# A change to a kernel

A Trainium2 kernel in Tile. Each change is traced through the code before it is run; then its result is given, and at the end why.

## The inputs

From the reference program:

~~~python
D_MODEL = 1024
BATCH = 1
SEQ = 256
DEPTH = 2
GRID_W = 64
CTX_LEN = 256
MLSTM_HEADS = 4
MLSTM_HEAD_DIM = D_MODEL // MLSTM_HEADS
D_MLSTM = MLSTM_HEADS * MLSTM_HEAD_DIM
MLSTM_CHUNK = 64
QK_CONV = 5
N_GATES = 2 * 2 * MLSTM_HEADS
FOURIER_GROUPS = 4
D_FOURIER = D_MODEL
FOURIER_GROUP_DIM = D_FOURIER // FOURIER_GROUPS
D_CONV = D_MODEL
DW_KERNEL = 31
D_FF = 2816
N_BRANCH = 3
D_BRANCH = D_MODEL
ALPHA = (2 * DEPTH) ** 0.25
BETA = (8 * DEPTH) ** -0.25
LN_EPS = 1e-5
IN_SIZES = (D_MLSTM, D_MLSTM, D_MLSTM, N_GATES, D_MLSTM, D_FOURIER, D_CONV, D_CONV, N_BRANCH * D_MODEL)
N_IN = sum(IN_SIZES)
N_QKVG = 3 * D_MLSTM + N_GATES
kernel_name = "hybrid_mlstm_fnet_conformer_prefix_dit"
_drawn_inputs = setup_inputs
def setup_inputs(seed: int = 0) -> dict:
    key = jax.random.key(seed)
    ks = jax.random.split(key, 24)
    nrm = lambda k, s: jax.random.normal(k, s, dtype=jnp.float32)
    i_bias = 0.1 * nrm(ks[10], (DEPTH, 2, 1, MLSTM_HEADS))
    f_bias = jnp.linspace(3.0, 6.0, MLSTM_HEADS, dtype=jnp.float32) + 0.1 * nrm(ks[11], (DEPTH, 2, 1, MLSTM_HEADS))
    return {
        "x": nrm(ks[0], (BATCH, SEQ, D_MODEL)),
        "c": nrm(ks[1], (BATCH, D_MODEL)),
        "ctx": nrm(ks[2], (BATCH, CTX_LEN, D_MODEL)),
        "c_ctx": nrm(ks[3], (D_MODEL,)),
        "w_ada": nrm(ks[4], (DEPTH, D_MODEL, 9 * D_MODEL)) * (0.5 * D_MODEL ** -0.5),
        "b_ada": 0.02 * nrm(ks[5], (DEPTH, 9 * D_MODEL)),
        "ln_g": 1.0 + 0.02 * nrm(ks[6], (DEPTH, 3, D_MODEL)),
        "ln_b": 0.02 * nrm(ks[7], (DEPTH, 3, D_MODEL)),
        "ffn_w1": nrm(ks[8], (DEPTH, 2, D_MODEL, D_FF)) * D_MODEL ** -0.5,
        "ffn_w3": nrm(ks[9], (DEPTH, 2, D_MODEL, D_FF)) * D_MODEL ** -0.5,
        "ffn_w2": nrm(ks[12], (DEPTH, 2, D_FF, D_MODEL)) * (D_FF ** -0.5 * BETA),
        "w_in": nrm(ks[13], (DEPTH, D_MODEL, N_IN)) * D_MODEL ** -0.5,
        "b_gates": jnp.concatenate([i_bias, f_bias], axis=2).reshape(DEPTH, N_GATES),
        "qk_conv_w": nrm(ks[14], (DEPTH, QK_CONV, 2 * D_MLSTM)) * QK_CONV ** -0.5,
        "mh_norm_g": 1.0 + 0.02 * nrm(ks[15], (DEPTH, D_MLSTM)),
        "dw_w": nrm(ks[16], (DEPTH, DW_KERNEL, D_CONV)) * DW_KERNEL ** -0.5,
        "dw_b": 0.02 * nrm(ks[17], (DEPTH, D_CONV)),
        "conv_norm_g": 1.0 + 0.02 * nrm(ks[18], (DEPTH, D_CONV)),
        "conv_norm_b": 0.02 * nrm(ks[19], (DEPTH, D_CONV)),
        "w_branch": nrm(ks[20], (DEPTH, N_BRANCH, D_BRANCH, D_MODEL)) * D_BRANCH ** -0.5,
        "w_out": nrm(ks[21], (DEPTH, D_MODEL, D_MODEL)) * (D_MODEL ** -0.5 * BETA),
    }
def setup_inputs(seed=0):
    import zlib
    import numpy as np
    out = dict(_drawn_inputs(seed))
    spreads = {}
    factors = {'ctx': 2.706,
     'c_ctx': 3.442,
     'b_ada': 5.534,
     'mh_norm_g': 49.999,
     'dw_b': 8.0,
     'conv_norm_g': 38.649,
     'conv_norm_b': 36.773}
    for name, (base, spread) in spreads.items():
        noise = np.random.default_rng([zlib.crc32(name.encode()), seed]).standard_normal(out[name].shape)
        drawn = base * np.exp(spread * noise) if base else spread * noise
        out[name] = jnp.asarray(drawn.astype(out[name].dtype))
    for name, factor in factors.items():
        out[name] = (out[name] * factor).astype(out[name].dtype)
    return out
~~~

## The kernel

This version passes the check below. Parts that the changes do not touch are left out, as marked.

~~~python
import math
from contextlib import ExitStack
import numpy as np
import concourse.bass as bass
from concourse import mybir
F32 = mybir.dt.float32
F32R = mybir.dt.float32r
AF = mybir.ActivationFunctionType
ALU = mybir.AluOpType
PSUM = bass.MemoryType.PSUM
L = 2
P = 128
D = 1024
KT = 8
TX = 256
NH = 4
DH = 256
FF = 2816
FT = 22
GROUPS = [range(0, 6), range(6, 14), range(14, 22)]
QKC = 5
DWC = 31
ALPHA = (2 * L) ** 0.25
EPS = 1e-5
GRID_W = 64
C_ADA = 0
C_LNG = 72
C_LNB = 96
C_QK = 120
C_MH = 200
C_DW = 208
C_DWB = 456
C_CNG = 464
C_CNB = 472
C_BG = 480
NPC = 481
T_Q, T_K, T_O, T_F, T_CV, T_CG, T_MG = 0, 8, 16, 24, 32, 40, 48
NST = 72
XR = slice(0, TX)
CR = slice(TX, 2 * TX)
def hybrid_kernel(tc, x, ctx, pos, cc, wada, pcol, w1, w3, w2a, w2b, wst, wv, wg, wbr, wout, dfc, dft, idn, lnrow, out):
    nc = tc.nc
    es = ExitStack()
    cst = es.enter_context(tc.tile_pool(name="cst", bufs=1))
    wp = es.enter_context(tc.tile_pool(name="wp", bufs=4))
    sp = es.enter_context(tc.tile_pool(name="sp", bufs=1))
    sm = es.enter_context(tc.tile_pool(name="sm", bufs=1))
    mmp = es.enter_context(tc.tile_pool(name="mmp", bufs=4, space=PSUM))
    atp = es.enter_context(tc.tile_pool(name="atp", bufs=4, space=PSUM))
    drp = es.enter_context(tc.tile_pool(name="drp", bufs=1, space=bass.MemoryType.DRAM))
    cnt = [0]
    def nm(s):
        cnt[0] += 1
        return f"{s}_{cnt[0]}"
    def slot(name, w=512, dt=F32):
        return sp.tile([P, 516], dt, tag="S", bufs=NS, name=nm(name))[:, :w]
    def pair(name, T):
        if T <= 256:
            t = slot(name, 512, F32R)
            return t[:, 0:T], t[:, 256:256 + T]
        return slot(name + "H", T, F32R), slot(name + "L", T, F32R)
    def aslot(name, w=512, dt=F32):
        return sp.tile([P, 516], dt, tag="A", bufs=NA, name=nm(name))[:, :w]
    def apair(name, T):
        if T <= 256:
            t = aslot(name, 512, F32R)
            return t[:, 0:T], t[:, 256:256 + T]
        return aslot(name + "H", T, F32R), aslot(name + "L", T, F32R)
    def own(name, bufs, w=512, full=512):
        return sp.tile([P, full], F32, tag=name, bufs=bufs, name=nm(name))[:, :w]
    def small(name, w, bufs=1):
        return sm.tile([P, w], F32, tag=name, bufs=bufs, name=nm(name))
    def bank(pool, name):
        return pool.tile([P, 512], F32, tag="ps", name=nm(name))
    act = nc.scalar.activation
    V = nc.vector
    PE = nc.tensor
    ident = cst.tile([P, P], F32, name="ident")
    nc.sync.dma_start(out=ident, in_=idn)
    sc = cst.tile([P, KT, 32], F32, name="sc")
    cct = cst.tile([P, KT, 2], F32, name="cct")
    nc.sync.dma_start(out=cct, in_=cc)
    pc = cst.tile([P, L, NPC], F32, name="pc")
    pw = aslot("pw", 272).rearrange("p (k c) -> p k c", k=4)
    onem = cst.tile([P, P], F32, name="onem")
    nc.gpsimd.memset(onem, 1.0 / D)
    ones = cst.tile([P, TX], F32, name="ones")
    nc.gpsimd.memset(ones, 1.0)
    mhalf = cst.tile([P, 8], F32, name="mhalf")
    nc.gpsimd.memset(mhalf, -0.5)
    nc.gpsimd.memset(sc, 0.0)
    act(sc[:, :, 0:2], cct, AF.Silu)
    pick = cst.tile([P, 2, 32], F32, name="pick")
    nc.gpsimd.memset(pick, 0.0)
    for s in range(2):
        nc.gpsimd.memset(pick[:, s, s:s + 1], 1.0)
    RT = cst.tile([P, 512], F32, name="RT")
    RM = cst.tile([P, 512], F32, name="RM")
    RMh = cst.tile([P, 512], F32R, name="RMh")
    RMl = cst.tile([P, 512], F32R, name="RMl")
    identr = cst.tile([P, P], F32R, name="identr")
    V.tensor_copy(identr, ident)
    me = cst.tile([P, 2], F32, name="me")
    nc.gpsimd.memset(RT, 0.0)
    nc.gpsimd.memset(RM, 0.0)
    nc.gpsimd.memset(me, 0.0)
    ada = [cst.tile([P, 9, 2, KT], F32, name=f"ada{l}") for l in range(L)]
    mod = [cst.tile([P, 3, 2, 2, KT], F32, name=f"mod{l}") for l in range(L)]
    lng = cst.tile([P, L, 2, 24], F32, name="lng")
    qkw = cst.tile([P, L, 80], F32, name="qkw")
    dww = cst.tile([P, L, 256], F32, name="dww")
    mhg = cst.tile([P, L, KT], F32, name="mhg")
    def col(l, c):
        return pc[:, l, c:c + 1]
    def prep_params():
        for l in range(L):
            V.tensor_scalar(lng[:, l, 0, :], pc[:, l, C_LNG:C_LNG + 24], ALPHA, None, op0=ALU.mult)
            V.tensor_scalar(lng[:, l, 1, :], pc[:, l, C_LNB:C_LNB + 24], ALPHA, None, op0=ALU.mult)
            V.tensor_copy(qkw[:, l, 0:40], pc[:, l, C_QK:C_QK + 40])
            V.tensor_scalar(qkw[:, l, 40:80], pc[:, l, C_QK + 40:C_QK + 80], DH ** -0.5, None, op0=ALU.mult)
            V.tensor_scalar(dww[:, l, 0:248], pc[:, l, C_DW:C_DW + 248], 0.5, None, op0=ALU.mult)
            V.tensor_scalar(mhg[:, l, :], pc[:, l, C_MH:C_MH + 8], 0.5, None, op0=ALU.mult)
    queue = []
    busy = [False]
    def bg(n):
        if busy[0]:
            return
        busy[0] = True
        while n > 0 and queue:
            try:
                next(queue[0])
                n -= 1
            except StopIteration:
                queue.pop(0)
        busy[0] = False
    def flush():
        while queue:
            bg(1)
    rate = [0.0]
    debt = [0.0]
    def tick():
        debt[0] += rate[0]
        n = int(debt[0])
        debt[0] -= n
        bg(n)
    def wchunk(src, w=1024):
        tick()
        with tc.high_priority(offset=PRE):
            raw = wp.tile([P, 1024], F32, tag="raw", bufs=NR, name=nm("raw"))[:, :w]
            nc.sync.dma_start(out=raw, in_=src)
            hi = wp.tile([P, 1024], F32R, tag="hi", bufs=NW, name=nm("whi"))[:, :w]
            lo = wp.tile([P, 1024], F32R, tag="lo", bufs=NW, name=nm("wlo"))[:, :w]
            act(hi, raw, AF.Copy)
            V.tensor_tensor(lo, raw, hi.bitcast(F32), op=ALU.subtract)
        return hi, lo
    def split_into(h, l, src):
        act(h, src, AF.Copy)
        V.tensor_tensor(l, src, h.bitcast(F32), op=ALU.subtract)
    def mm3(ps, W, X, ks, cs, first=True, last=True):
        n = len(ks)
        for i, kt in enumerate(ks):
            wh = W[0][:, i * P:(i + 1) * P]
            wl = W[1][:, i * P:(i + 1) * P]
            xh, xl = X[kt][0][:, cs], X[kt][1][:, cs]
            PE.matmul(ps, wh, xh, start=first and i == 0, stop=False)
            PE.matmul(ps, wh, xl, start=False, stop=False)
            PE.matmul(ps, wl, xh, start=False, stop=last and i == n - 1)
    def proj(tiles, X, nk, T, halves):
        parts = [XR, CR] if halves and T == 512 else [slice(0, T)]
        for r in parts:
            for ps, W, *x_only in tiles:
                if r == XR or not any(x_only):
                    mm3(ps[:, r], W, X, range(nk), r)
    def streams(T):
        return [(0, XR)] if T == TX else [(0, XR), (1, CR)]
    def ada_job(l, v):
        ss = range(1 if l == L - 1 and v > 4 else 2)
        for half in range(2):
            accs = [own("acc", 2) for _ in ss]
            for kt in range(0, KT, 2):
                raw = wp.tile([P, 1024], F32, tag="raw", bufs=NR, name=nm("araw"))
                nc.sync.dma_start(out=raw.rearrange("p (k c) -> p k c", k=2),
                                  in_=wada[l, kt * P:(kt + 2) * P, v * D + 512 * half:v * D + 512 * half + 512]
                                  .rearrange("(k p) c -> p k c", k=2))
                for k in range(2):
                    w = raw[:, 512 * k:512 * k + 512]
                    for s in ss:
                        c = sc[:, kt + k, s:s + 1]
                        if kt + k == 0:
                            V.tensor_scalar(accs[s], w, c, None, op0=ALU.mult)
                        else:
                            V.scalar_tensor_tensor(accs[s], w, c, accs[s], op0=ALU.mult, op1=ALU.add)
                yield
            ps = bank(atp, "adaps")
            for s in ss:
                for j in range(4):
                    PE.matmul(ps[32 * j:32 * j + 32, 0:P], pick[:, s, :], accs[s][:, j * P:(j + 1) * P],
                              start=s == 0, stop=s == ss[-1])
            rows = own("adar", 1, P, P)
            act(rows, ps[:, 0:P], AF.Copy)
            pt = bank(atp, "adat")
            PE.transpose(pt[:, 0:P], rows, ident)
            view = pt[:, 0:P].rearrange("p (j q) -> p j q", j=4)
# ... lines 204 to 208 left out
        if kind == 2 and sub != 1:
            V.tensor_scalar(ada[l][:, v, 0:len(ss), :], ada[l][:, v, 0:len(ss), :], 0.5, None, op0=ALU.mult)
        if kind == 1:
            for s in ss:
                sh, scl = ada[l][:, v - 1, s, :], ada[l][:, v, s, :]
                A, B = mod[l][:, sub, 0, s, :], mod[l][:, sub, 1, s, :]
# ... lines 215 to 223 left out
    def need(l, *vs):
        while any((l, v) not in ready_ada for v in vs):
            bg(1)
    def modcol(l, sub, which, s, dt):
        need(l, 3 * sub, 3 * sub + 1)
        return mod[l][:, sub, which, s, dt:dt + 1]
    def gatecol(l, sub, s, dt):
        need(l, 3 * sub + 2)
        return ada[l][:, 3 * sub + 2, s, dt:dt + 1]
    class Norm:
        def __init__(self):
            self.acc = {}
            self.rest = {0: [], 1: []}
        def add(self, s, y, late=False):
            if late:
                q = own("sq", 2, 256, 256)
                act(q, y, AF.Square)
                self.rest[s].append((y[:, 0:P], y[:, P:2 * P], q[:, 0:P], q[:, P:2 * P]))
                return
            if s not in self.acc:
# ... lines 244 to 251 left out
            V.tensor_tensor(a[:, 256:512], a[:, 256:512], q, op=ALU.add)
        def token_stats(self, s, pool=atp, center=None):
            ps = bank(pool, "lnps")
            for j in range(4):
# ... lines 256 to 263 left out
            rr = small("lnrr", 4, 2)
            nc.gpsimd.tensor_tensor(rr[:, 0:2], red, mhalf[:, 0:2], op=ALU.pow)
            if center:
                center(st)
# ... lines 268 to 270 left out
        def stats(self, s):
            rr = self.token_stats(s)
            pb = bank(atp, "lnb")
            for j in range(4):
                PE.matmul(pb[:, j * P:(j + 1) * P], rr[:, j:j + 1].to_broadcast([P, P]), ident, start=True, stop=True)
            bc = own("lnbc", 2)
            act(bc, pb, AF.Copy)
            return bc
    def norm_tile(bc, y):
        V.tensor_tensor(y, y, bc[:, 0:256], op=ALU.mult)
        V.tensor_tensor(y, y, bc[:, 256:512], op=ALU.add)
    def new_operand(T):
        return [pair("op", T) for _ in range(KT)]
    def modulate(src, U, dt, l, sub, s, r):
        u = own("u", 3, 256, 256)
        act(u, src, AF.Identity, scale=modcol(l, sub, 0, s, dt), bias=modcol(l, sub, 1, s, dt))
        split_into(U[dt][0][:, r], U[dt][1][:, r], u)
    def ln_close(bc, s, r, ys, nxt, U):
        for dt in range(KT):
            y = ys[dt][:, r]
            norm_tile(bc, y)
            modulate(y, U, dt, nxt[0], nxt[1], s, r)
    later = []
    def rescale(ys, l, j):
        for dt in range(KT):
            y = ys[dt]
            act(y, y, AF.Identity, scale=lng[:, l, 0, 8 * j + dt:8 * j + dt + 1],
                bias=lng[:, l, 1, 8 * j + dt:8 * j + dt + 1])
    def run_later():
        while later:
            later.pop(0)()
    class Output:
        def __init__(self):
            self.rows = []
            for n in range(4):
                t = aslot("lnrow")
                nc.sync.dma_start(out=t, in_=lnrow[:, n, :])
                self.rows.append(t)
            self.ps = [[bank(atp, "outps") for _ in range(2)] for _ in range(2)]
        def add(self, dt, y, g):
            c = dt % 4 * P
            yg = own("u", 3, 256, 256)
            act(yg, y, AF.Copy, scale=g)
            for tt in range(2):
                PE.transpose(self.ps[dt // 4][tt][:, c:c + P], yg[:, tt * P:(tt + 1) * P], ident)
        def finish(self, N):
            cent = {}
            def center(st):
                nm_ = small("nmean", 2)
                V.tensor_scalar(nm_, st[:, 0:2], -1.0, None, op0=ALU.mult)
                for hf in range(2):
                    for tt in range(2):
                        cent[hf, tt] = o = aslot("outs")
                        V.scalar_tensor_tensor(o, self.rows[hf], nm_[:, tt:tt + 1], self.ps[hf][tt],
                                               op0=ALU.mult, op1=ALU.add)
# ... lines 326 to 331 left out
    def residual(ps, ys, dt, l, sub, s, r, psr):
        V.scalar_tensor_tensor(ys[dt][:, r], ps[:, psr], gatecol(l, sub, s, dt), ys[dt][:, r],
                               op0=ALU.mult, op1=ALU.add)
    def closing(ys, l, sub, T, get_chunk, X, ks, nxt):
        N = Norm()
        O = Output() if nxt is None else None
        tail = TAIL if T == 512 else 0
        U = None
        for dt in range(KT - tail):
            ps = bank(mmp, "clo")
            mm3(ps[:, 0:T], get_chunk(dt), X, ks, slice(0, T))
            for s, r in streams(T):
                residual(ps, ys, dt, l, sub, s, r, r)
                N.add(s, ys[dt][:, r], T == TX and dt == KT - 1)
            if O and dt:
                O.add(dt - 1, ys[dt - 1], col(l, C_LNG + 8 * sub + dt - 1))
        bcs = {}
        if tail:
            W = {dt: get_chunk(dt) for dt in range(KT - tail, KT)}
            for s, r in streams(T):
                for dt in range(KT - tail, KT):
                    ps = bank(mmp, "clo")
                    mm3(ps[:, 0:256], W[dt], X, ks, r)
                    residual(ps, ys, dt, l, sub, s, r, slice(0, 256))
                    N.add(s, ys[dt][:, r], s == 0 and dt == KT - 1)
                bcs[s] = N.stats(s)
        if O:
            O.add(KT - 1, ys[KT - 1], col(l, C_LNG + 8 * sub + KT - 1))
            O.finish(N)
            return None
        U = new_operand(T)
        for s, r in streams(T):
            ln_close(bcs[s] if s in bcs else N.stats(s), s, r, ys, nxt, U)
        later.append(lambda y=ys: rescale(y, l, sub))
        return U
    def ffn(l, i, X, ys, T, nxt):
        sub = 2 * i
        G = {}
        def gated(fts, halves=False):
            tiles = []
            for ft in fts:
                for n, w in enumerate((w1, w3)):
                    W = ready[ft][n] if ft in ready else wchunk(w[l, i, ft])
                    tiles.append((bank(mmp, "ffps"), W))
                ready.pop(ft, None)
            proj(tiles, X, KT, T, halves)
            for n, ft in enumerate(fts):
                p1, p3 = tiles[2 * n][0], tiles[2 * n + 1][0]
                sg = aslot("sg", T)
                act(sg, p1[:, 0:T], AF.Silu)
                V.tensor_tensor(sg, p3[:, 0:T], sg, op=ALU.mult)
                G[ft] = pair("g", T) if T == TX else (aslot("gh", T, F32R), slot("gl", T, F32R))
                split_into(G[ft][0], G[ft][1], sg)
        gated([0, 1], not ready)
        run_later()
        for ft in range(2, 7):
            gated([ft])
        for gi, grp in enumerate(GROUPS):
            def chunk(dt):
                if gi == 0:
                    return wchunk(w2a[l, i, dt], 768)
                return wchunk(w2b[l, i, gi - 1, dt])
            if gi == 2:
                flush()
                U = closing(ys, l, sub, T, chunk, G, list(grp), nxt)
                break
            for dt in range(KT):
                ps = bank(mmp, "w2ps")
                mm3(ps[:, 0:T], chunk(dt), G, list(grp), slice(0, T))
                for s, r in streams(T):
                    residual(ps, ys, dt, l, sub, s, r, r)
            for ft in grp:
                del G[ft]
            for ft in range(grp[-1] + 2, min(grp[-1] + 10, FT)):
                gated([ft])
        return U
    def conv_taps(dst, src, wcols, n, T):
        dv = dst.rearrange("p (s t) -> p s t", t=TX)
        sv = src.rearrange("p (s t) -> p s t", t=TX)
        for j in range(n):
            o = j - n // 2
            if o == 0:
                continue
            a, b = max(0, -o), TX - max(0, o)
            V.scalar_tensor_tensor(dv[:, :, a:b], sv[:, :, a + o:b + o], wcols[:, j:j + 1], dv[:, :, a:b],
                                   op0=ALU.mult, op1=ALU.add)
            yield
    def mixer(l, X, ys, nxt):
        TQ = 512 if l == 0 else TX
        last = l == L - 1
        hs = drp.tile([KT, P, TQ], F32, name=f"hs{l}")
        cs = drp.tile([KT, P, TQ], F32, name=f"cs{l}")
        pg = bank(mmp, "gps")
        first = [(pg, wchunk(wg[l]))]
        early = {}
        for t in (T_K, T_K + 1, T_Q):
            early[t] = bank(atp, "qk")
            first.append((early[t], wchunk(wst[l, t]), t == T_Q and last))
        proj(first, X, KT, 512, True)
        (restore,) = later
        del later[:]
        for dt in range(KT):
            nc.sync.dma_start(out=hs[dt], in_=ys[dt][:, 0:TQ])
        gs = aslot("gs")
        act(gs, pg, AF.Identity, bias=col(l, C_BG))
# ... lines 437 to 440 left out
        act(lf, lf, AF.Ln, bias=ones[:, 0:1])
        V.tensor_scalar(mn, gs, 0.0, None, op0=ALU.min)
        V.tensor_tensor(lf, mn, lf, op=ALU.subtract)
        RF = aslot("RF")
        for s, r in ((1, CR), (0, XR)):
            for d in range(2):
                q = 64 * d
                def rev(ap):
                    return ap[:, ::-1] if d else ap
                V.tensor_tensor_scan(rev(RF[q:q + 4, r]), ones[q + 32:q + 36, :], rev(lf[q + 32:q + 36, r]), 0.0,
                                     op0=ALU.mult, op1=ALU.add)
                V.tensor_tensor(RT[q:q + 4, r], gs[q:q + 4, r], RF[q:q + 4, r], op=ALU.subtract)
                V.tensor_tensor_scan(rev(RM[q:q + 4, r]), rev(RT[q:q + 4, r]), rev(RT[q:q + 4, r]),
                                     0.0 if s else me[q:q + 4, 0:1], op0=ALU.max, op1=ALU.max)
                V.tensor_tensor(RT[q + 32:q + 36, r], RF[q:q + 4, r], RM[q:q + 4, r], op=ALU.add)
                if s:
                    e = r.start if d else r.stop - 1
                    V.tensor_tensor(me[q:q + 4, 0:1], RF[q:q + 4, e:e + 1], RM[q:q + 4, e:e + 1], op=ALU.add)
                    V.tensor_copy(me[q:q + 4, 1:2], RF[q:q + 4, e:e + 1])
        pt = bank(atp, "gt")
        for tt in range(4):
            PE.transpose(pt[:, tt * P:(tt + 1) * P], RT[:, tt * P:(tt + 1) * P], ident)
# ... lines 463 to 466 left out
        act(enm, pv[:, :, :, 32:36], AF.Exp, scale=-1.0)
        split_into(RMh, RMl, RM)
        E = small("E", 8)
        idv = ident.rearrange("p (d q) -> p d q", d=2)[:, :, 0:4]
        V.tensor_scalar(E.rearrange("p (d h) -> p d h", d=2), idv, me[:, 1:2], None, op0=ALU.mult)
        pe = bank(atp, "pe")
        PE.matmul(pe[:, 0:8], ones[:, 0:P], E, start=True, stop=True)
        fend = small("fend", 8)
# ... lines 475 to 478 left out
        NC = Norm()
        def conv_job(dt):
# ... lines 481 to 495 left out
            for s, r in streams(TQ):
                NC.add(s, y[:, r])
            nc.sync.dma_start(out=cs[dt], in_=y)
            yield
        for dt in range(KT):
            queue.append(conv_job(dt))
        rate[0] = (RC1 if last else RC0) / 100
        Ha = [slot("ha", TQ) for _ in range(KT)]
        Vt = {}
        def qk_tile(t, tile, T):
            if t + tile in early:
                ps = early.pop(t + tile)
            else:
                ps = bank(mmp, "qk")
                proj([(ps, wchunk(wst[l, t + tile]))], X, KT, T, False)
            o = slot("qk", T)
            w = qkw[:, l, 5 * (t + tile):5 * (t + tile) + 5]
            act(o, ps[:, 0:T], AF.Identity, scale=w[:, 2:3])
            for _ in conv_taps(o, ps[:, 0:T], w, QKC, T):
                pass
            return o
        def v_pair(hp):
            Ws = [wchunk(wv[l, hp, c]) for c in range(4)]
            for t0 in (0, 2):
                pss = [bank(mmp, "v") for _ in range(2)]
                for kt in range(KT):
                    wh, wl = (w[:, (kt % 2) * 512:(kt % 2) * 512 + 512] for w in Ws[kt // 2])
                    for ps, tt in zip(pss, (t0, t0 + 1)):
                        xh, xl = (a[:, tt * P:(tt + 1) * P] for a in X[kt])
                        PE.matmul(ps, xh, wh, start=kt == 0, stop=False)
                        PE.matmul(ps, xh, wl, start=False, stop=False)
                        PE.matmul(ps, xl, wh, start=False, stop=kt == KT - 1)
                for ps, tt in zip(pss, (t0, t0 + 1)):
                    v = slot("v", 516)
                    vv = v.rearrange("p (h e) -> p h e", h=2)
                    act(vv[:, :, 0:256], ps.rearrange("p (h e) -> p h e", h=2), AF.Copy)
                    V.tensor_scalar(vv[:, :, 256:258], vv[:, :, 0:2], 1.0, 1.0, op0=ALU.min, op1=ALU.max)
                    Vt[2 * hp, tt] = v[:, 0:257]
                    Vt[2 * hp + 1, tt] = v[:, 258:515]
        lay = [[(0, 0, 256), (256, 128, 128)], [(0, 0, 128), (128, 0, 256)]]
        def weigh(h, s, qT, kT):
            c0 = TX * s
            def scores(k0):
                ps = bank(atp, "pS")
                for st in range(2):
                    for kt in range(2):
                        PE.matmul(ps[:, st * 256:(st + 1) * 256], kT[kt][:, k0 + st * P:k0 + (st + 1) * P],
                                  qT[kt][:, c0:c0 + 256], start=kt == 0, stop=kt == 1)
                return ps
            pS = scores(c0)
            pC = scores(TX) if s == 0 else None
            Pm, Pc = [], []
            for d in range(2):
                pb = bank(atp, "pb")
                one = identr[:, 64 * d + h:64 * d + h + 1].to_broadcast([P, P])
                PE.matmul(pb[:, 0:256], one, RMh[:, c0:c0 + 256], start=True, stop=False)
                PE.matmul(pb[:, 0:256], one, RMl[:, c0:c0 + 256], start=False, stop=True)
                if s == 0:
# ... lines 554 to 557 left out
                    V.tensor_tensor(w, pC, w, op=ALU.mult)
                    Pc.append(w)
                pm = aslot("pm", 384)
                for st, (c, t, n) in enumerate(lay[d]):
                    act(pm[:, c:c + n], pb[:, t:t + n], AF.Exp, scale=-1.0, bias=acol[:, 2 * s + st, d, h:h + 1])
                    dc = c + (st * P - t)
                    sgn = -1 if d else 1
                    nc.gpsimd.affine_select(pm[:, dc:dc + P], pm[:, dc:dc + P], pattern=[[sgn, P]],
                                            compare_op=ALU.is_ge, fill=0.0, base=0, channel_multiplier=-sgn)
                    V.tensor_tensor(pm[:, c:c + n], pS[:, st * 256 + t:st * 256 + t + n], pm[:, c:c + n], op=ALU.mult)
                Pm.append(pm)
            return Pm, Pc
        def values(h, s, Pm, Pc):
            hh = aslot("hh")
            for tt in range(2):
                ho = hh[:, tt * 256:(tt + 1) * 256]
                rc = small("rc", 2, 4)
                for d in range(2):
                    pn = bank(atp, "pn")
                    terms = []
                    for st, (c, t, n) in enumerate(lay[d]):
                        if t <= tt * P < t + n:
                            cc_ = c + tt * P - t
                            terms.append((Pm[d][:, cc_:cc_ + P], Vt[h, 2 * s + st]))
                    if s == 0:
                        for st in range(2):
                            terms.append((Pc[d][:, st * 256 + tt * P:st * 256 + (tt + 1) * P], Vt[h, 2 + st]))
                    for n, (a, b) in enumerate(terms):
                        PE.matmul(pn[:, 0:257], a, b, start=n == 0, stop=n == len(terms) - 1)
                    act(rc[:, d:d + 1], pn[:, 256:257], AF.Abs)
                    V.tensor_scalar(rc[:, d:d + 1], rc[:, d:d + 1], enm[:, 2 * s + tt, d, h:h + 1], None, op0=ALU.max)
                    V.reciprocal(rc[:, d:d + 1], rc[:, d:d + 1])
                    if d == 0:
                        act(ho, pn[:, 0:256], AF.Copy, scale=rc[:, 0:1])
                    else:
                        V.scalar_tensor_tensor(ho, pn[:, 0:256], rc[:, 1:2], ho, op0=ALU.mult, op1=ALU.add)
# ... lines 594 to 597 left out
                rs = small("rs", 2, 4)
                V.tensor_scalar(rs[:, 0:1], mv[:, 1:2], EPS, None, op0=ALU.add)
                nc.gpsimd.tensor_tensor(rs[:, 1:2], rs[:, 0:1], mhalf[:, 0:1], op=ALU.pow)
                V.tensor_scalar(ho, ho, mv[:, 0:1], rs[:, 1:2], op0=ALU.subtract, op1=ALU.mult)
            return hh
        def gated_heads(h, s, hh, so):
            c0 = TX * s
            pT = bank(atp, "pT")
            for vt in range(2):
                for tt in range(2):
                    PE.transpose(pT[:, vt * 256 + tt * P:vt * 256 + tt * P + P],
                                 hh[:, tt * 256 + vt * P:tt * 256 + vt * P + P], ident)
            for vt in range(2):
                V.tensor_tensor(Ha[2 * h + vt][:, c0:c0 + 256], pT[:, vt * 256:(vt + 1) * 256],
                                so[vt][:, c0:c0 + 256], op=ALU.mult)
        gates = {}
        def gate_ahead(b, dt):
            pm_ = bank(mmp, "mg")
            proj([(pm_, wchunk(wst[l, T_MG + 8 * b + dt]))], X, KT, TQ, False)
            gates[b, dt] = th = aslot("th", TQ)
            act(th, pm_[:, 0:TQ], AF.Tanh, scale=0.5)
        done = []
        kTs = {}
        def keys(h):
            if h < NH and h not in kTs:
                kTs[h] = [qk_tile(T_K, 2 * h + i, 512) for i in range(2)]
        for h in range(NH):
# ... lines 625 to 635 left out
            for i in range(2):
                dt = 2 * h + i
                ps = bank(mmp, "o")
                proj([(ps, wchunk(wst[l, T_O + dt]))], X, KT, TQ, False)
                o = slot("so", TQ)
                act(o, ps[:, 0:TQ], AF.Tanh, scale=0.5)
                act(o, o, AF.Identity, scale=mhg[:, l, dt:dt + 1], bias=mhg[:, l, dt:dt + 1])
                so.append(o)
            for n in order:
                done.append((h, n, values(h, n, *pw_.pop(n)), so))
        for dt in range(LA0):
            gate_ahead(0, dt)
        while done:
            gated_heads(*done.pop(0))
        merged = [None] * KT
        def branch(b, H, at=None, do=None):
            for dt in range(KT):
                if dt == at:
                    do()
                if (b, dt) not in gates:
                    gate_ahead(b, dt)
                th = gates.pop((b, dt))
                pb_ = bank(mmp, "br")
                proj([(pb_, wchunk(wbr[l, b, dt]))], H, KT, TQ, False)
                if b == 0:
                    merged[dt] = slot("mrg", TQ)
                    V.scalar_tensor_tensor(merged[dt], th, 1.0, pb_[:, 0:TQ], op0=ALU.add, op1=ALU.mult)
                else:
                    V.scalar_tensor_tensor(th, th, 1.0, pb_[:, 0:TQ], op0=ALU.add, op1=ALU.mult)
                    V.tensor_tensor(merged[dt], merged[dt], th, op=ALU.add)
        def operand_of(src):
            U = []
            for dt in range(KT):
                U.append(pair("op", TQ))
                split_into(U[dt][0], U[dt][1], src[dt])
            return U
        def table(src, w):
            raw = aslot("tabr", w)
            nc.sync.dma_start(out=raw, in_=src)
            t = (aslot("tabh", w, F32R), aslot("tabl", w, F32R))
            split_into(t[0], t[1], raw)
            return t
        chan = table(dfc, 512)
        time = [table(dft[:, k, :], 516) for k in range(2)]
        branch(0, operand_of(Ha))
        del Ha
        mid = small("mid", 16)
        midr = [sm.tile([P, 16], F32R, tag=t, bufs=1, name=nm(t)) for t in ("midh", "midl")]
        Hb = [None] * KT
        def groups(g):
            fT = []
            for i in range(2):
                ps = bank(mmp, "f")
                proj([(ps, wchunk(wst[l, T_F + 2 * g + i]))], X, KT, TQ, False)
                f = apair("f", TQ)
                split_into(f[0], f[1], ps[:, 0:TQ])
                fT.append(f)
            return fT
        def over_channels(g, s, fT):
            pq = []
            ps = bank(atp, "pq")
            for tt in range(2):
                o = ps[:, tt * 256:(tt + 1) * 256]
                for ct in range(2):
                    fh, fl = (a[:, s * TX + tt * P:s * TX + (tt + 1) * P] for a in fT[ct])
                    ch, cl = (a[:, ct * 256:(ct + 1) * 256] for a in chan)
                    PE.matmul(o, fh, ch, start=ct == 0, stop=False)
                    PE.matmul(o, fh, cl, start=False, stop=False)
                    PE.matmul(o, fl, ch, start=False, stop=ct == 1)
            for tt in range(2):
                o = ps[:, tt * 256:(tt + 1) * 256]
                t = aslot("pq", 512, F32R)
                hi, lo = t[:, 0:256], t[:, 256:512]
                V.tensor_copy(mid[:, (2 * s + tt) * 4 + g:(2 * s + tt) * 4 + g + 1], o[:, P:P + 1])
                act(hi[:, 0:P], o[:, 0:P], AF.Copy)
                act(hi[:, P:256], o[:, P:256], AF.Copy, scale=-1.0)
                V.tensor_tensor(lo[:, 0:P], o[:, 0:P], hi[:, 0:P].bitcast(F32), op=ALU.subtract)
                V.scalar_tensor_tensor(lo[:, P:256], o[:, P:256], -1.0, hi[:, P:256].bitcast(F32),
                                       op0=ALU.mult, op1=ALU.subtract)
                z = t.bitcast(F32).rearrange("p (a b) -> p a b", a=2)[:, :, P:P + 1]
                nc.gpsimd.memset(z, 0.0)
                pq.append((hi, lo))
            return pq
        def over_time(g, s, r, pq):
            ps = bank(atp, "hb")[:, 0:TX + 2]
            n = 0
            for tt in range(2):
                for part in range(2):
                    ph, pl = (a[:, part * P:(part + 1) * P] for a in pq[tt])
                    ch, cl = (a[:, part * 258:(part + 1) * 258] for a in time[tt])
                    PE.matmul(ps, ph, ch, start=n == 0, stop=False)
                    PE.matmul(ps, ph, cl, start=False, stop=False)
                    PE.matmul(ps, pl, ch, start=False, stop=n == 3)
                    n += 1
            fwd, bwd = ps[:, 0:TX], ps[:, 1:TX + 1][:, ::-1]
            split_into(Hb[g][0][:, r], Hb[g][1][:, r], fwd)
            split_into(Hb[4 + g][0][:, r], Hb[4 + g][1][:, r], bwd)
        fT = [groups(0)]
        for g in range(4):
            Hb[g] = pair("op", TQ)
            Hb[4 + g] = pair("op", TQ)
            pqs = [over_channels(g, s, fT[g]) for s, r in streams(TQ)]
            if g < 3:
                fT.append(groups(g + 1))
            for s, r in streams(TQ):
                over_time(g, s, r, pqs[s])
        n = 8 * len(streams(TQ))
        split_into(midr[0][:, 0:n], midr[1][:, 0:n], mid[:, 0:n])
        ps = bank(atp, "mid")[0:4]
        for s, r in streams(TQ):
            for tt in range(2):
                mh, ml = (m[:, (2 * s + tt) * 4:(2 * s + tt) * 4 + 4] for m in midr)
                ch, cl = (a[:, 0:TX] for a in time[tt])
                PE.matmul(ps[:, r], mh, ch, start=tt == 0, stop=False)
                PE.matmul(ps[:, r], mh, cl, start=False, stop=False)
                PE.matmul(ps[:, r], ml, ch, start=False, stop=tt == 1)
        rows = [a[0:4] for a in apair("mid", TQ)]
        split_into(rows[0], rows[1], ps[:, 0:TQ])
        for g in range(4):
            for part in range(2):
                nc.sync.dma_start(out=Hb[4 + g][part][0:1, :].bitcast(F32),
                                  in_=rows[part][g:g + 1, :].bitcast(F32))
        Hc = []
        def conv_norm():
# ... lines 760 to 762 left out
            for dt in range(KT):
                y = aslot("cn", TQ)
                nc.sync.dma_start(out=y, in_=cs[dt])
                for s, r in streams(TQ):
                    norm_tile(bcs[s], y[:, r])
                act(y, y, AF.Silu, scale=col(l, C_CNG + dt), bias=col(l, C_CNB + dt))
                hc = pair("op", TQ)
                split_into(hc[0], hc[1], y)
                Hc.append(hc)
        branch(1, Hb, CNAT, conv_norm)
        del Hb
        for dt in range(LA2):
            gate_ahead(2, dt)
        branch(2, Hc)
        del Hc
        M = []
        ys = []
        for dt in range(KT):
            m = pair("op", TQ)
            act(m[0], merged[dt], AF.Copy, scale=0.5)
            V.scalar_tensor_tensor(m[1], merged[dt], 0.5, m[0].bitcast(F32), op0=ALU.mult, op1=ALU.subtract)
            M.append(m)
            merged[dt] = None
            y = slot("y", TQ)
            nc.sync.dma_start(out=y, in_=hs[dt])
            ys.append(y)
        restore(ys)
        U = closing(ys, l, 1, TQ, lambda dt: wchunk(wout[l, dt]), M, range(KT), nxt)
        return U, ys
    U = new_operand(512)
    ys = [slot("y") for _ in range(KT)]
    ready = {}
    for part in range(4):
        ps = bank(atp, "adaps")
        dts = range(2 * part, 2 * part + 2)
        k2 = slice(2 * part, 2 * part + 2)
        for kt in range(0, KT, 2):
            raw = wp.tile([P, 1024], F32, tag="raw", bufs=NR, name=nm("araw"))
            for k in range(2):
                nc.sync.dma_start(out=raw[:, 512 * k:512 * k + 512].rearrange("p (v c) -> p v c", v=2),
                                  in_=wada[0, (kt + k) * P:(kt + k + 1) * P, 0:2 * D]
                                  .rearrange("k (v c) -> k v c", v=2)[:, :, 256 * part:256 * part + 256])
            for k in range(2):
                for j in range(4):
                    PE.matmul(ps[32 * j:32 * j + 32, 0:P], sc[:, kt + k, :],
                              raw[:, 512 * k + P * j:512 * k + P * j + P],
                              start=kt + k == 0, stop=kt + k == KT - 1)
            if part == 0 and kt == 0:
                nc.sync.dma_start(out=pw, in_=pos)
                nc.sync.dma_start(out=pc, in_=pcol)
            if kt % 4 == 2:
                dt = 2 * part + kt // 4
                nc.sync.dma_start(out=ys[dt][:, XR], in_=x[:, dt, :])
                nc.sync.dma_start(out=ys[dt][:, CR], in_=ctx[:, dt, :])
                yv = ys[dt][:, XR].rearrange("p (r c) -> p r c", c=GRID_W)
                pv = pw[:, dt, 0:4].unsqueeze(2) if dt < 4 else pw[:, dt - 4, 4:4 + GRID_W].unsqueeze(1)
                V.tensor_tensor(yv, yv, pv.to_broadcast([P, 4, GRID_W]), op=ALU.add)
        rows = own("adar", 1, P, P)
        act(rows, ps[:, 0:P], AF.Copy)
        pt = bank(atp, "adat")
        PE.transpose(pt[:, 0:P], rows, ident)
        view = pt[:, 0:P].rearrange("p (v hf q) -> p v hf q", v=2, hf=2)
        for v in range(2):
            bias = pc[:, 0, C_ADA + 8 * v + 2 * part:C_ADA + 8 * v + 2 * part + 2]
            for s in range(2):
                V.tensor_tensor(ada[0][:, v, s, k2], view[:, v, :, s], bias, op=ALU.add)
        for s in range(2):
            V.tensor_scalar(mod[0][:, 0, 0, s, k2], ada[0][:, 1, s, k2], 1.0, None, op0=ALU.add)
            V.tensor_copy(mod[0][:, 0, 1, s, k2], ada[0][:, 0, s, k2])
        for dt in dts:
            for s, r in streams(512):
                modulate(ys[dt][:, r], U, dt, 0, 0, s, r)
        ready.setdefault(part // 2, []).append(wchunk((w1, w3)[part % 2][0, 0, part // 2]))
    for dt in range(KT):
        act(ys[dt], ys[dt], AF.Copy, scale=ALPHA)
    prep_params()
    jobs = [(0, v) for v in range(2, 9)] + [(1, v) for v in range(9)]
    def background(n, r):
        queue.extend(ada_job(*j) for j in jobs[:n])
        del jobs[:n]
        rate[0] = r / 100
    background(J0, RA0)
    U = ffn(0, 0, U, ys, 512, (0, 1))
    rate[0] = 0.0
    U, ys = mixer(0, U, ys, (0, 2))
    background(J1, RA1)
    U = ffn(0, 1, U, ys, 512, (1, 0))
    background(len(jobs), RA2)
    U = ffn(1, 0, U, ys, 512, (1, 1))
    rate[0] = 0.0
    U, ys = mixer(1, U, ys, (1, 2))
    ffn(1, 1, U, ys, TX, None)
    es.close()
NS = 40
NA = 14
NR = 4
NW = 5
PRE = 140
TAIL = 4
J0 = 7
J1 = 4
RA0 = 135
RA1 = 75
RA2 = 75
RC0 = 240
RC1 = 255
LA0 = 2
LA2 = 2
CNAT = 6
def _tiles(w, cols):
    *lead, K, M = w.shape
    n = len(lead)
    a = w.reshape(*lead, K // P, P, M // cols, cols)
    a = a.transpose(*range(n), n + 2, n + 1, n, n + 3)
    return np.ascontiguousarray(a).reshape(*lead, M // cols, P, K // P * cols)
def _cols(a):
    *lead, K = a.shape
    a = a.reshape(*lead, K // P, P)
    return np.moveaxis(a, -1, 0)
def _sincos(rows, cols, d):
    quarter = d // 4
    f = np.float32
    omega = f(1.0) / (f(10000.0) ** (np.arange(quarter, dtype=f) / f(quarter)))
    r = np.arange(rows, dtype=f)[:, None] * omega
    c = np.arange(cols, dtype=f)[:, None] * omega
    re = np.concatenate([np.sin(r), np.cos(r)], axis=-1)
    ce = np.concatenate([np.sin(c), np.cos(c)], axis=-1)
    return np.concatenate([re.T.reshape(4, P, rows), ce.T.reshape(4, P, cols)], axis=2).transpose(1, 0, 2).astype(f)
def _feature_major(a):
    return np.ascontiguousarray(a.T.reshape(KT, P, -1).transpose(1, 0, 2))
def layout(i):
# ... lines 894 to 896 left out
    a["ctx"] = _feature_major(i["ctx"][0])
    a["pos"] = _sincos(TX // GRID_W, GRID_W, D)
    a["cc"] = np.ascontiguousarray(np.stack([_cols(i["c"][0]), _cols(i["c_ctx"])], axis=-1))
    a["wada"] = np.ascontiguousarray(i["w_ada"])
# ... lines 901 to 932 left out
    a["wout"] = _tiles(i["w_out"], P)
    n = np.arange(TX)
    ang = 2 * math.pi * ((n[:, None] * n[None, :]) % TX) / TX
    cos, sin = (f(ang).astype(np.float32) / np.float32(16) for f in (np.cos, np.sin))
    a["dfc"] = np.concatenate([cos[:, 0:P + 1], sin[:, 1:P]], axis=1).reshape(2, P, 256).transpose(1, 0, 2).reshape(P, 512)
    tab = np.concatenate([cos, cos[:, 0:2], sin, sin[:, 0:2]], axis=1)
    a["dft"] = tab.reshape(2, P, 516).transpose(1, 0, 2)
    rows = np.stack([i["ln_g"][L - 1, 2], i["ln_b"][L - 1, 2]]).reshape(1, 4, 512)
    a["lnrow"] = np.broadcast_to(rows, (P, 4, 512))
    a["idn"] = np.eye(P, dtype=np.float32)
    return {k: np.ascontiguousarray(v) for k, v in a.items()}
NAMES = ["x", "ctx", "pos", "cc", "wada", "pcol", "w1", "w3", "w2a", "w2b", "wst", "wv", "wg", "wbr", "wout", "dfc",
         "dft", "idn", "lnrow"]
def kernel(**inputs):
    import concourse.bacc as bacc
# ... lines 948 to 952 left out
    for k in NAMES:
        v = arrays[f"in_{k}_dram"]
        aps.append(nc.dram_tensor(f"in_{k}_dram", v.shape, mybir.dt.from_np(v.dtype), kind="ExternalInput").ap())
    o = nc.dram_tensor("out_0_dram", (TX, D), F32, kind="ExternalOutput").ap()
    with TileContext(nc) as tc:
        hybrid_kernel(tc, *aps, o)
    r = run_bass_kernel_spmd(nc, [arrays], core_ids=[0])
    return r.results[0]["out_0_dram"].reshape(1, TX, D)
~~~

## The check

Each version is built for the chip and then run in the instruction-level simulator with its race detector on. The run must end, and the outputs must be finite and agree with the reference within bounds. A version can fail by a data race, a semaphore race, a deadlock, NaN or inf, wrong values, a read of memory that it has not written, or a refusal by the build. The simulator fills memory that was never written with NaN and refuses most reads of bytes that still belong to an earlier tile. Tile gives a tile its slot at its first write; tiles of one tag take their slots in the order in which the code first writes them, while other ready work may be reordered; a deadlock over slots is found when the kernel is built.

## Change 1, to the kernel above

~~~diff
--- before.py
+++ after.py
@@ -53,14 +53,16 @@
         cnt[0] += 1
         return f"{s}_{cnt[0]}"
     def slot(name, w=512, dt=F32):
-        return sp.tile([P, 516], dt, tag="S", bufs=NS, name=nm(name))[:, :w]
+        return sp.tile([P, 512], dt, tag="S", bufs=NS, name=nm(name))[:, :w]
+    def vslot(name, w=512, dt=F32):
+        return sp.tile([P, 516], dt, tag="V", bufs=8, name=nm(name))[:, :w]
     def pair(name, T):
         if T <= 256:
             t = slot(name, 512, F32R)
             return t[:, 0:T], t[:, 256:256 + T]
         return slot(name + "H", T, F32R), slot(name + "L", T, F32R)
     def aslot(name, w=512, dt=F32):
-        return sp.tile([P, 516], dt, tag="A", bufs=NA, name=nm(name))[:, :w]
+        return sp.tile([P, 512], dt, tag="A", bufs=NA, name=nm(name))[:, :w]
     def apair(name, T):
         if T <= 256:
             t = aslot(name, 512, F32R)
@@ -75,6 +77,8 @@
     act = nc.scalar.activation
     V = nc.vector
     PE = nc.tensor
+    pad = sp.tile([P, 48], F32, tag="pad", bufs=1, name="pad")
+    nc.gpsimd.memset(pad[0:1, 0:1], 0.0)
     ident = cst.tile([P, P], F32, name="ident")
     nc.sync.dma_start(out=ident, in_=idn)
     sc = cst.tile([P, KT, 32], F32, name="sc")
@@ -526,7 +530,7 @@
                         PE.matmul(ps, xh, wl, start=False, stop=False)
                         PE.matmul(ps, xl, wh, start=False, stop=kt == KT - 1)
                 for ps, tt in zip(pss, (t0, t0 + 1)):
-                    v = slot("v", 516)
+                    v = vslot("v", 516)
                     vv = v.rearrange("p (h e) -> p h e", h=2)
                     act(vv[:, :, 0:256], ps.rearrange("p (h e) -> p h e", h=2), AF.Copy)
                     V.tensor_scalar(vv[:, :, 256:258], vv[:, :, 0:2], 1.0, 1.0, op0=ALU.min, op1=ALU.max)
@@ -658,7 +662,7 @@
                 pb_ = bank(mmp, "br")
                 proj([(pb_, wchunk(wbr[l, b, dt]))], H, KT, TQ, False)
                 if b == 0:
-                    merged[dt] = slot("mrg", TQ)
+                    merged[dt] = vslot("mrg", TQ)
                     V.scalar_tensor_tensor(merged[dt], th, 1.0, pb_[:, 0:TQ], op0=ALU.add, op1=ALU.mult)
                 else:
                     V.scalar_tensor_tensor(th, th, 1.0, pb_[:, 0:TQ], op0=ALU.add, op1=ALU.mult)
@@ -669,14 +673,15 @@
                 U.append(pair("op", TQ))
                 split_into(U[dt][0], U[dt][1], src[dt])
             return U
-        def table(src, w):
+        def table(src, w, how):
             raw = aslot("tabr", w)
-            nc.sync.dma_start(out=raw, in_=src)
+            nc.sync.dma_start(out=raw.rearrange(how, c=256), in_=src)
             t = (aslot("tabh", w, F32R), aslot("tabl", w, F32R))
             split_into(t[0], t[1], raw)
             return t
-        chan = table(dfc, 512)
-        time = [table(dft[:, k, :], 516) for k in range(2)]
+        chan = table(dfc, 512, "p (a c) -> p (a c)")
+        time = [table(dft[:, k, :].rearrange("p (a c) -> p a c", c=258)[:, :, 0:256], 512, "p (a c) -> p a c")
+                for k in range(2)]
         branch(0, operand_of(Ha))
         del Ha
         mid = small("mid", 16)
@@ -717,19 +722,22 @@
                 pq.append((hi, lo))
             return pq
         def over_time(g, s, r, pq):
-            ps = bank(atp, "hb")[:, 0:TX + 2]
+            ps = bank(atp, "hb")[:, 0:TX]
             n = 0
             for tt in range(2):
                 for part in range(2):
                     ph, pl = (a[:, part * P:(part + 1) * P] for a in pq[tt])
-                    ch, cl = (a[:, part * 258:(part + 1) * 258] for a in time[tt])
+                    ch, cl = (a[:, part * TX:(part + 1) * TX] for a in time[tt])
                     PE.matmul(ps, ph, ch, start=n == 0, stop=False)
                     PE.matmul(ps, ph, cl, start=False, stop=False)
                     PE.matmul(ps, pl, ch, start=False, stop=n == 3)
                     n += 1
-            fwd, bwd = ps[:, 0:TX], ps[:, 1:TX + 1][:, ::-1]
-            split_into(Hb[g][0][:, r], Hb[g][1][:, r], fwd)
-            split_into(Hb[4 + g][0][:, r], Hb[4 + g][1][:, r], bwd)
+            split_into(Hb[g][0][:, r], Hb[g][1][:, r], ps)
+            a, b = r.start, r.start + 1
+            back = ps[:, 1:TX][:, ::-1]
+            split_into(Hb[4 + g][0][:, b:r.stop], Hb[4 + g][1][:, b:r.stop], back)
+            act(Hb[4 + g][0][:, a:b], ps[:, 0:1], AF.Copy)
+            V.tensor_tensor(Hb[4 + g][1][:, a:b], ps[:, 0:1], Hb[4 + g][0][:, a:b].bitcast(F32), op=ALU.subtract)
         fT = [groups(0)]
         for g in range(4):
             Hb[g] = pair("op", TQ)
@@ -782,15 +790,14 @@
             act(m[0], merged[dt], AF.Copy, scale=0.5)
             V.scalar_tensor_tensor(m[1], merged[dt], 0.5, m[0].bitcast(F32), op0=ALU.mult, op1=ALU.subtract)
             M.append(m)
-            merged[dt] = None
-            y = slot("y", TQ)
+            y, merged[dt] = merged[dt], None
             nc.sync.dma_start(out=y, in_=hs[dt])
             ys.append(y)
         restore(ys)
         U = closing(ys, l, 1, TQ, lambda dt: wchunk(wout[l, dt]), M, range(KT), nxt)
         return U, ys
     U = new_operand(512)
-    ys = [slot("y") for _ in range(KT)]
+    ys = [vslot("y") for _ in range(KT)]
     ready = {}
     for part in range(4):
         ps = bank(atp, "adaps")
@@ -853,7 +860,7 @@
     U, ys = mixer(1, U, ys, (1, 2))
     ffn(1, 1, U, ys, TX, None)
     es.close()
-NS = 40
+NS = 32
 NA = 14
 NR = 4
 NW = 5
~~~

### Trace

1. The hunks in order, without judgement.
 - `slot`: tag "S" tiles go from 516 to 512 columns. `vslot` is new: tag "V", 516 columns, bufs=8. `aslot`: tag "A", 516 to 512 columns.
 - `pad`: a new [P, 48] tile, with one element memset on gpsimd.
 - `v_pair`: the eight `v` tiles move from S to V.
 - `branch`: the eight `merged` tiles move from S to V.
 - `table`: gains `how`; `time` becomes 512 wide, with 256 columns each of cos and sin.
 - `over_time`: `ps` is 256 wide, and the reversed copy is split into 255 columns plus one.
 - Mixer end: `y` reuses the `merged[dt]` tile instead of a new S tile.
 - Start: the eight `ys` tiles come from V.
 - `NS` goes from 40 to 32.

2. Space. S, V and A before, with each 2064-byte slot padded to 2080: 40 × 2080 + 14 × 2080 = 112320 bytes per partition. After: 32 × 2048 + 8 × 2080 + 14 × 2048 = 110848, and `pad` adds 192, giving 111040. The total falls, so no space refusal comes from this. `pad` is never read, so its unwritten elements reach nothing.

3. Does any S or A user still ask for more than 512 columns? `slot("v", 516)` became `vslot("v", 516)`, and `vv` rearranges 516 into 2 × 258, which V holds. The former 516-wide `aslot` tables now pass w=512. `pw` is 272, `pm` 384, `pq` 512. Closed by `table(..., 512, ...)`.

4. `table`. For `dft`, each k gives 516 columns, viewed as [P, 2, 258] and cut to [P, 2, 256]. The destination `raw` is 512 columns viewed as [P, 2, 256]. The shapes match, every byte of `raw` is written, and `split_into` reads 512. For `dfc`, the pattern "p (a c) -> p (a c)" leaves the 512 columns as they are. The `mid` product reads `a[:, 0:TX]`, which is still the cosine half.

5. `over_time`. Formerly `bwd` was `ps[:, 1:257]` reversed, so output t took column 256 − t. Now outputs 1 to 255 take `ps[:, 1:TX][:, ::-1]`: output 1 takes column 255, output 128 takes column 128, output 255 takes column 1. Output 0 formerly took column 256; `layout` builds that as `cos[:, 0:2]` and `sin[:, 0:2]`, copies of column 0, so `ps[:, 0:1]` is the same value. The bounds `a`, `b` follow `r.start`, so stream 1 writes 256 and 257 to 511. The name `a` in the comprehensions is local to them. ScalarE and VectorE may read PSUM as fp32, and one input of the subtraction is PSUM and the other SBUF, within the Trainium skill's limit (PSUM page) of one PSUM tensor input for VectorE. The row 0 DMA into `Hb[4 + g]` follows in code order, and Tile orders it.

6. V over time. Initial `ys`: 8 tiles, last read by `nc.sync.dma_start(out=hs[dt], in_=ys[dt][:, 0:TQ])`. Then 8 `v` tiles: two `hp` values × `t0` in (0, 2) × two. Their last readers are the matmuls in `values`, all issued before `branch(0, ...)`. Then 8 `merged` tiles, reused as `y`. Does anything hold an old `ys` past the `hs` store? `(restore,) = later` takes the deferred rescale, and it is called as `restore(ys)` with the new list. So each generation of eight frees before the next needs it. The lines between 625 and 635, where `v_pair` is called, are left out; the count of eight comes from `Vt` holding four heads by four token tiles.

7. The in-place `y`. `act(m[0], merged[dt], ...)` and the `m[1]` instruction read the tile, then the DMA overwrites it. Tile tracks the write after read on one tile. The widths agree, both TQ. No stale value follows.

8. S in the first ffn, T=512. X takes 16 slots (`pair` gives two tiles when T > 256). The `gl` tiles: fts 0 to 6 first, then after group 0 deletes 6, fts 7 to 14 are added, leaving 9 live. 16 + 9 = 25. At closing, 8 `gl` and 16 for the new U make 24, with the old X dead. Within 32.

9. S in mixer 0 during the heads. X is 16 slots, and Ha is up to 8: `slot("ha", TQ)`. `v` no longer counts here, so 8 slots are left for `qk` and `so` tiles. Before: 40 − 16 − 8 − 8 = 8. The margin is unchanged here.

10. S at `branch(0, operand_of(Ha))` in mixer 0, TQ=512. `operand_of` makes `pair("op", 512)`, two S tiles per dt, and `split_into` reads Ha[dt] into both. Is X still live? Yes: `branch` calls `gate_ahead(b, dt)` for dt ≥ 2 with X, `groups` projects X, and gates of branches 1 and 2 read X too. Each of its 16 tiles is read until gate (2, 7). So X 16 + Ha 8 = 24, leaving 8 free even with every other S tile gone.
 - dt=0: H and L take 2, then Ha[0] frees: 7 free.
 - dt=3: after it, 4 free.
 - dt=6: after it, 8 − 7 = 1 free.
 - dt=7: H takes the last slot. L needs another. Held: X 16, H 8, L 7, Ha[7] 1 = 32.

11. Can anything release a slot then? Ha[7] is read by `V.tensor_tensor(l, src, h.bitcast(F32), ...)`, the instruction that first writes L[7], so it frees only after the slot it needs is given. The H and L tiles are read by each `br` product, and every product runs over `range(KT)`, kt=7 included, so none finishes without L[7]. Can X retire early by reordering? Its readers include all remaining gates. Each gate needs an mmp bank, and banks of tag "ps" are first written in order; the first `br` bank cannot drain without operand 7. Only four mmp banks exist, so gate (2, 7) cannot pass the stalled `br` products. X stays.

12. Check against the passing code: at 40 slots, `v` was dead by then, so X 16 + op 16 + Ha[7] 1 = 33 fitted. Later X 16 + op 16 + `mrg` 8 = 40 fitted exactly. Moving `mrg` to V removes those 8 from the later peak, but the 33 of the handover stays above 32. Left-out `conv_job` tiles could only add to the load.

13. Remaining places. Mixer 1 has TQ=256, so its operands take 8 slots and the handover is small. The Fourier phase has X 16 plus `Hb` 16 = 32, with the branch 0 operand freed before. These do not precede the fault.

14. Weighing: the table, the reversal and the V tag hold up. The handover from Ha to its operand in mixer 0 needs 33 S slots with 32 present, on every schedule, because the last slot's release depends on the write that waits for it. The forecast is a slot deadlock, found while building.

Verdict before the run: it deadlocks (chance of passing: 4 in 100).

### Result

The version deadlocked.

~~~text
DeadlockException: Deadlock detected!
Tile opL_1037_6277 (needed by I-6279, InstTensorTensor from kernel.py::162) is waiting for a slot of tag 'S' of pool 'sp' (bufs=32); all of that tag's slots are held by ha_632_3929, opH_1022_6248, opH_1024_6252, opH_1026_6256, opH_1028_6260, opH_1030_6264, opH_1032_6268, opH_1034_6272, opH_1036_6276, opH_566_3530, opH_568_3532, opH_570_3534, opH_572_3536, opH_574_3538, opH_576_3540, opH_578_3542, opH_580_3544, opL_1023_6249, opL_1025_6253, opL_1027_6257, opL_1029_6261, opL_1031_6265, opL_1033_6269, opL_1035_6273, opL_567_3531, opL_569_3533, opL_571_3535, opL_573_3537, opL_575_3539, opL_577_354 [cut]
Tile whi_1077_6550 (needed by I-6552, InstActivation from kernel.py::157) is waiting for a slot of tag 'hi' of pool 'wp' (bufs=5); all of that tag's slots are held by whi_1040_6289, whi_1045_6326, whi_1055_6402, whi_1067_6485, whi_1073_6519.
Tile raw_1096_6696 (needed by I-6697, InstDMACopy from kernel.py::154) is waiting for a slot of tag 'raw' of pool 'wp' (bufs=4); all of that tag's slots are held by raw_1076_6548, raw_1079_6578, raw_1086_6620, raw_1091_6659.
Tile cv_1071_6516 (needed by I-6523, InstMatmult from kernel.py::169) is waiting for a slot of tag 'ps' of pool 'mmp' (bufs=4); all of that tag's slots are held by br_1038_6280, br_1043_6319, br_1053_6395, br_1063_6469.
If the tiles on a line above must be live at the same time, raise bufs= for their tag or give some of them another tag.
  line 964, in kernel: with TileContext(nc) as tc:
~~~

## Trying a fix

Steps 10 and 11 found this: opL_1037 is L[7], and the 32 S holders are ha_632, 8 opH and 7 opL of the operand, and X's 16, the last names being cut. A repair must supply one slot; V's `v` tiles are dead there, so V costs no space.

~~~diff
--- before.py
+++ after.py
@@ -671,5 +671,8 @@
             U = []
             for dt in range(KT):
-                U.append(pair("op", TQ))
+                if TQ > 256 and dt == KT - 1:
+                    U.append((slot("opH", TQ, F32R), vslot("opL", TQ, F32R)))
+                else:
+                    U.append(pair("op", TQ))
                 split_into(U[dt][0], U[dt][1], src[dt])
             return U
~~~

S now peaks at 16 + 8 + 7 + 1 = 32 in the handover. V holds L[7] and `merged` 0 to 6; `merged[7]` waits only for the last branch 0 product, which needs no slot from it. Space is unchanged. The Fourier phase and the closing each need exactly 32 S slots, as tight as 40 was before. The new risk is a left-out conv tile in S during a full phase. Chance of passing: 80 in 100.

The patched version passed the check.

The run confirms that the build and the simulator accept 32 `S` slots and 8 `V` slots with `L[7]` in `V`; the patched version was not run on a chip. The patch cures the fault for the check and keeps the whole change. `merged[7]` already needed the last branch 0 product, so its slot wait adds little order. By the slot count `NS = 33` would also do, but its 2048 bytes more put the sum of step 2 at 113088, which is 768 above that of the passing kernel; whether that fits is not shown, and it is not run. The conv risk named in the forecast rested on left-out lines. The forecast's 32 for the closing is a possible peak and not a need: the products that read `M` ask for no `S` slot, so `M` can free before the new `U` takes its slots.

## Why change 1 failed

The rule comes from the code and the message: a tag deadlocks when every one of its slots is held by a tile whose last use depends on the write that waits for a slot. Here that write is the subtraction that reads `Ha[7]` and first writes `L[7]`. `NS = 40` protected these lines before the change, since the handover needs 33. The patch draws the missing slot from `V`, whose release does not depend on that write.

On a chip. The build stops while the instructions are being ordered, so no program exists and nothing reaches a chip.

The trace in hindsight. Steps 10 and 11 decided it and hold: they reach the 32 held tiles, the missing low half and the `Ha[7]` release. Step 12's 33 agrees too.

Step 13 counts X 16 + `Hb` 16 = 32 but leaves out the 16 slots that `conv_norm` asks for in `Hc`. `Hb` can free without them, since the `br` products of branch 1 need no `S` slot. The patched version completes that phase with 32 slots, which settles the doubt for the simulator. It also settles the `V` tag, the cut tables and the split reversal there. Step 6 rests partly on left-out lines for where `v_pair` is called.

To carry over. When a change moves tiles to a new tag and lowers the old tag's `bufs`, recount the live slots at each handover, above all where one list is converted into a list of pairs while a third list stays live. Count the last source tile together with its full destination pair when one instruction both reads that source and first writes half of the pair.
